# Rescheduling norm sums, FFN step order and weight loads across the SP, Pool, PE and DVE queues of the trunk kernel

A Trainium2 kernel in raw Bass, reviewed for correctness before it was run.

## The reference

~~~python
import math
import jax
import jax.numpy as jnp
from jax import lax
import numpy as np
D_MODEL = 1024
BATCH = 1
SEQ = 1024
DEPTH = 2
N_META = 16
HEAD_DIM = 128
HA = 4
HB = 4
DA = HA * HEAD_DIM
DB = HB * HEAD_DIM
CONV_WIDTH = 4
CHUNK = 64
Q_BLOCK = 128
W_IN_COLS = 4 * DA + 2 * HA + 3 * DB
SSM_WIDTH = D_MODEL
GROUP = 16
N_GROUPS = SSM_WIDTH // GROUP
STATE = 64
D_FF = int(math.ceil(8 * D_MODEL / 3 / 256)) * 256
N_EVEN = (DEPTH + 1) // 2
N_ODD = DEPTH // 2
EPS = 1e-6
kernel_name = "hybrid_deltanet_stickbreak_s5_trunk"
def rms_norm(x, w):
    xf = x.astype(jnp.float32)
    y = xf * lax.rsqrt(jnp.mean(xf * xf, axis=-1, keepdims=True) + EPS)
    return (y * w.astype(jnp.float32)).astype(x.dtype)
def gated_rms_norm(o, z, w):
    of = o.astype(jnp.float32)
    y = of * lax.rsqrt(jnp.mean(of * of, axis=-1, keepdims=True) + EPS) * w.astype(jnp.float32)
    return (y * jax.nn.silu(z.astype(jnp.float32))).astype(z.dtype)
def l2_normalize(t):
    return t * lax.rsqrt(jnp.sum(t * t, axis=-1, keepdims=True) + EPS)
def pad_seq(t, front, back):
    return jnp.pad(t, [(0, 0), (front, back)] + [(0, 0)] * (t.ndim - 2))
def causal_depthwise_conv(x, w):
    k_len = w.shape[0]
    return lax.conv_general_dilated(
        x, w[:, None, :], window_strides=(1,), padding=[(k_len - 1, 0)],
        dimension_numbers=("NWC", "WIO", "NWC"), feature_group_count=x.shape[-1])
def gated_delta_rule_chunked(q, k, v, g, beta):
    bsz, seq_len, n_h, dk = q.shape
    dv = v.shape[-1]
    n_chunks = seq_len // CHUNK
    def chunks(t):
        t = t.reshape((bsz, n_chunks, CHUNK, n_h) + t.shape[3:])
        return jnp.moveaxis(jnp.moveaxis(t, 1, 0), 3, 2)
    qc, kc, vc, gc, bc = chunks(q), chunks(k), chunks(v), chunks(g), chunks(beta)
    G = jnp.cumsum(gc, axis=-1)
    incl = jnp.tril(jnp.ones((CHUNK, CHUNK), dtype=bool))
    strict = jnp.tril(jnp.ones((CHUNK, CHUNK), dtype=bool), -1)
    diff = G[..., :, None] - G[..., None, :]
    decay = jnp.where(incl, jnp.exp(jnp.where(incl, diff, 0.0)), 0.0)
    kb = kc * bc[..., None]
    lower = jnp.where(strict, jnp.einsum("nbhid,nbhjd->nbhij", kb, kc) * decay, 0.0)
    eye = jnp.eye(CHUNK, dtype=lower.dtype)
    rhs = jnp.concatenate([vc * bc[..., None], kb * jnp.exp(G)[..., None]], axis=-1)
    sol = lax.linalg.triangular_solve(lower + eye, rhs, left_side=True, lower=True,
                                      unit_diagonal=True)
    u_c, w_c = sol[..., :dv], sol[..., dv:]
    qk = jnp.where(incl, jnp.einsum("nbhid,nbhjd->nbhij", qc, kc) * decay, 0.0)
    q_dec = qc * jnp.exp(G)[..., None]
    k_dec = kc * jnp.exp(G[..., -1:] - G)[..., None]
    g_last = jnp.exp(G[..., -1])
    def step(S, xs):
        qk_n, qd_n, kd_n, u_n, w_n, gl_n = xs
        v_new = u_n - jnp.einsum("bhck,bhkv->bhcv", w_n, S)
        o = jnp.einsum("bhck,bhkv->bhcv", qd_n, S) + jnp.einsum("bhij,bhjv->bhiv", qk_n, v_new)
        S = S * gl_n[..., None, None] + jnp.einsum("bhck,bhcv->bhkv", kd_n, v_new)
        return S, o
    S0 = jnp.zeros((bsz, n_h, dk, dv), dtype=qc.dtype)
    _, o = lax.scan(step, S0, (qk, q_dec, k_dec, u_c, w_c, g_last))
    o = jnp.moveaxis(jnp.moveaxis(o, 2, 3), 0, 1)
    return o.reshape(bsz, seq_len, n_h, dv)
def stick_breaking_attention(q, k, v):
    bsz, seq_len, n_h, dh = q.shape
    n_blocks = -(-seq_len // Q_BLOCK)
    lp = n_blocks * Q_BLOCK
    q, k, v = pad_seq(q, 0, lp - seq_len), pad_seq(k, 0, lp - seq_len), pad_seq(v, 0, lp - seq_len)
    scale = dh ** -0.5
    key_pos = jnp.arange(lp)
    def block(start):
        qb = lax.dynamic_slice_in_dim(q, start, Q_BLOCK, axis=1)
        z = jnp.einsum("bqhd,bkhd->bhqk", qb, k, preferred_element_type=jnp.float32) * scale
        causal = key_pos[None, :] < (start + jnp.arange(Q_BLOCK))[:, None]
        log_1m = jnp.where(causal, jax.nn.log_sigmoid(-z), 0.0)
        csum = jnp.cumsum(log_1m, axis=-1)
        log_w = jax.nn.log_sigmoid(z) + (csum[..., -1:] - csum)
        w = jnp.where(causal, jnp.exp(log_w), 0.0)
        return jnp.einsum("bhqk,bkhd->bqhd", w.astype(v.dtype), v)
    out = lax.map(block, jnp.arange(n_blocks) * Q_BLOCK)
    out = jnp.moveaxis(out, 0, 1).reshape(bsz, lp, n_h, dh)
    return out[:, :seq_len]
def deltanet_stickbreak_mixer(u, w_in, conv_w, a_log, dt_bias, out_norm, w_out):
    bsz, seq_len, _ = u.shape
    proj = u @ w_in
    qkv_a, z_a, b_a, a_a, qkv_b = jnp.split(
        proj, [3 * DA, 4 * DA, 4 * DA + HA, 4 * DA + 2 * HA], axis=-1)
    qkv_a = jax.nn.silu(causal_depthwise_conv(qkv_a, conv_w)).astype(jnp.float32)
    q_a, k_a, v_a = (t.reshape(bsz, seq_len, HA, HEAD_DIM) for t in jnp.split(qkv_a, 3, axis=-1))
    q_a = l2_normalize(q_a) * HEAD_DIM ** -0.5
    k_a = l2_normalize(k_a)
    beta = jax.nn.sigmoid(b_a.astype(jnp.float32))
    g = -jnp.exp(a_log.astype(jnp.float32)) * jax.nn.softplus(
        a_a.astype(jnp.float32) + dt_bias.astype(jnp.float32))
    front = CHUNK - N_META
    back = (-(seq_len + front)) % CHUNK
    o_a = gated_delta_rule_chunked(pad_seq(q_a, front, back), pad_seq(k_a, front, back),
                                   pad_seq(v_a, front, back), pad_seq(g, front, back),
                                   pad_seq(beta, front, back))[:, front:front + seq_len]
    o_a = gated_rms_norm(o_a, z_a.reshape(bsz, seq_len, HA, HEAD_DIM), out_norm)
    q_b, k_b, v_b = (t.reshape(bsz, seq_len, HB, HEAD_DIM) for t in jnp.split(qkv_b, 3, axis=-1))
    o_b = stick_breaking_attention(q_b, k_b, v_b)
    o = jnp.concatenate([o_a.reshape(bsz, seq_len, DA), o_b.reshape(bsz, seq_len, DB)], axis=-1)
    return o @ w_out
def s5_mixer(u, w_in, lam_re, lam_im, log_step, b_re, b_im, c_re, c_im, d_skip, w_glu):
    bsz, seq_len, _ = u.shape
    h = (u @ w_in).astype(jnp.float32)
    hg = h.reshape(bsz, seq_len, N_GROUPS, GROUP)
    lam_re = lam_re.astype(jnp.float32)
    lam_im = lam_im.astype(jnp.float32)
    dt = jnp.exp(log_step.astype(jnp.float32))[:, None]
    mag = jnp.exp(lam_re * dt)
    a_re = mag * jnp.cos(lam_im * dt)
    a_im = mag * jnp.sin(lam_im * dt)
    den = lam_re * lam_re + lam_im * lam_im
    f_re = ((a_re - 1.0) * lam_re + a_im * lam_im) / den
    f_im = (a_im * lam_re - (a_re - 1.0) * lam_im) / den
    b_re = b_re.astype(jnp.float32)
    b_im = b_im.astype(jnp.float32)
    bb_re = f_re[..., None] * b_re - f_im[..., None] * b_im
    bb_im = f_re[..., None] * b_im + f_im[..., None] * b_re
    bu_re = jnp.einsum("gpc,blgc->lbgp", bb_re, hg)
    bu_im = jnp.einsum("gpc,blgc->lbgp", bb_im, hg)
    a_re_l = jnp.broadcast_to(a_re, (seq_len, 1, N_GROUPS, STATE))
    a_im_l = jnp.broadcast_to(a_im, (seq_len, 1, N_GROUPS, STATE))
    def combine(e1, e2):
        ar1, ai1, br1, bi1 = e1
        ar2, ai2, br2, bi2 = e2
        return (ar1 * ar2 - ai1 * ai2, ar1 * ai2 + ai1 * ar2,
                ar2 * br1 - ai2 * bi1 + br2, ar2 * bi1 + ai2 * br1 + bi2)
    _, _, x_re, x_im = lax.associative_scan(combine, (a_re_l, a_im_l, bu_re, bu_im), axis=0)
    y = (jnp.einsum("gcp,lbgp->blgc", c_re.astype(jnp.float32), x_re)
         - jnp.einsum("gcp,lbgp->blgc", c_im.astype(jnp.float32), x_im))
    y = y.reshape(bsz, seq_len, SSM_WIDTH) + d_skip.astype(jnp.float32) * h
    y = jax.nn.gelu(y).astype(u.dtype)
    val, gate = jnp.split(y @ w_glu, 2, axis=-1)
    return val * jax.nn.sigmoid(gate)
def swiglu_ffn(x, w_gate, w_up, w_down):
    return (jax.nn.silu(x @ w_gate) * (x @ w_up)) @ w_down
def setup_inputs(seed: int = 0) -> dict:
    key = jax.random.key(seed)
    ks = jax.random.split(key, 32)
    f32 = jnp.float32
    def nrm(k, shape, scale):
        return jax.random.normal(k, shape, f32) * scale
    def gain(k, shape):
        return 1.0 + 0.02 * jax.random.normal(k, shape, f32)
    dt = jnp.exp(jax.random.uniform(ks[13], (N_EVEN, HA), f32, math.log(1e-3), math.log(1e-1)))
    lam_im0 = jnp.pi * jnp.arange(STATE, dtype=f32)
    return {
        "x": nrm(ks[0], (BATCH, SEQ, D_MODEL), 1.0),
        "meta_tokens": nrm(ks[1], (N_META, D_MODEL), 1.0),
        "norm_mix_pre": gain(ks[2], (DEPTH, D_MODEL)),
        "norm_mix_post": gain(ks[3], (DEPTH, D_MODEL)),
        "norm_ffn_pre": gain(ks[4], (DEPTH, D_MODEL)),
        "norm_ffn_post": gain(ks[5], (DEPTH, D_MODEL)),
        "ffn_w_gate": nrm(ks[6], (DEPTH, D_MODEL, D_FF), D_MODEL ** -0.5),
        "ffn_w_up": nrm(ks[7], (DEPTH, D_MODEL, D_FF), D_MODEL ** -0.5),
        "ffn_w_down": nrm(ks[8], (DEPTH, D_FF, D_MODEL), D_FF ** -0.5),
        "hyb_w_in": nrm(ks[9], (N_EVEN, D_MODEL, W_IN_COLS), D_MODEL ** -0.5),
        "hyb_conv_w": nrm(ks[10], (N_EVEN, CONV_WIDTH, 3 * DA), CONV_WIDTH ** -0.5),
        "dn_a_log": jnp.log(jax.random.uniform(ks[11], (N_EVEN, HA), f32, 1.0, 16.0)),
        "dn_dt_bias": dt + jnp.log(-jnp.expm1(-dt)),
        "dn_out_norm": gain(ks[12], (N_EVEN, HEAD_DIM)),
        "hyb_w_out": nrm(ks[14], (N_EVEN, DA + DB, D_MODEL), (DA + DB) ** -0.5),
        "ssm_w_in": nrm(ks[15], (N_ODD, D_MODEL, SSM_WIDTH), D_MODEL ** -0.5),
        "ssm_lambda_re": -0.5 + 0.01 * jax.random.normal(ks[16], (N_ODD, N_GROUPS, STATE), f32),
        "ssm_lambda_im": lam_im0 + 0.01 * jax.random.normal(ks[17], (N_ODD, N_GROUPS, STATE), f32),
        "ssm_log_step": jax.random.uniform(ks[18], (N_ODD, N_GROUPS), f32, math.log(1e-3), math.log(1e-1)),
        "ssm_b_re": nrm(ks[19], (N_ODD, N_GROUPS, STATE, GROUP), (2 * GROUP) ** -0.5),
        "ssm_b_im": nrm(ks[20], (N_ODD, N_GROUPS, STATE, GROUP), (2 * GROUP) ** -0.5),
        "ssm_c_re": nrm(ks[21], (N_ODD, N_GROUPS, GROUP, STATE), (2 * STATE) ** -0.5),
        "ssm_c_im": nrm(ks[22], (N_ODD, N_GROUPS, GROUP, STATE), (2 * STATE) ** -0.5),
        "ssm_d": nrm(ks[23], (N_ODD, SSM_WIDTH), 1.0),
        "ssm_w_glu": nrm(ks[24], (N_ODD, SSM_WIDTH, 2 * D_MODEL), SSM_WIDTH ** -0.5),
    }
def reference(x, meta_tokens, norm_mix_pre, norm_mix_post, norm_ffn_pre, norm_ffn_post,
              ffn_w_gate, ffn_w_up, ffn_w_down, hyb_w_in, hyb_conv_w, dn_a_log, dn_dt_bias,
              dn_out_norm, hyb_w_out, ssm_w_in, ssm_lambda_re, ssm_lambda_im, ssm_log_step,
              ssm_b_re, ssm_b_im, ssm_c_re, ssm_c_im, ssm_d, ssm_w_glu):
    bsz = x.shape[0]
    meta = jnp.broadcast_to(meta_tokens[None].astype(x.dtype), (bsz, N_META, x.shape[-1]))
    h = jnp.concatenate([meta, x], axis=1)
    for i in range(DEPTH):
        j = i // 2
        hn = rms_norm(h, norm_mix_pre[i])
        if i % 2 == 0:
            m = deltanet_stickbreak_mixer(hn, hyb_w_in[j], hyb_conv_w[j], dn_a_log[j],
                                          dn_dt_bias[j], dn_out_norm[j], hyb_w_out[j])
        else:
            m = s5_mixer(hn, ssm_w_in[j], ssm_lambda_re[j], ssm_lambda_im[j], ssm_log_step[j],
                         ssm_b_re[j], ssm_b_im[j], ssm_c_re[j], ssm_c_im[j], ssm_d[j], ssm_w_glu[j])
        h = h + rms_norm(m.astype(h.dtype), norm_mix_post[i])
        hn = rms_norm(h, norm_ffn_pre[i])
        f = swiglu_ffn(hn, ffn_w_gate[i], ffn_w_up[i], ffn_w_down[i])
        h = h + rms_norm(f, norm_ffn_post[i])
    return h[:, N_META:]
_drawn_inputs = setup_inputs
def setup_inputs(seed=0):
    import zlib
    import numpy as np
    out = dict(_drawn_inputs(seed))
    spreads = {}
    factors = {'norm_mix_post': 2.724,
     'norm_ffn_post': 3.451,
     'dn_out_norm': 5.081,
     'ssm_lambda_re': 200.0,
     'ssm_lambda_im': 30.296,
     'ssm_log_step': 33.28,
     'ssm_b_re': 41.288,
     'ssm_b_im': 41.872,
     'ssm_c_re': 41.576,
     'ssm_c_im': 41.632}
    for name, (base, spread) in spreads.items():
        noise = np.random.default_rng([zlib.crc32(name.encode()), seed]).standard_normal(out[name].shape)
        drawn = base * np.exp(spread * noise) if base else spread * noise
        out[name] = jnp.asarray(drawn.astype(out[name].dtype))
    for name, factor in factors.items():
        out[name] = (out[name] * factor).astype(out[name].dtype)
    return out
~~~

## The kernel before

This version passed the check below.

Parts that the change does not touch are left out, as marked.

~~~python
from contextlib import ExitStack
import numpy as np
import concourse.bass as bass
from concourse import mybir
F32 = mybir.dt.float32
F32R = mybir.dt.float32r
I32 = mybir.dt.int32
ALU = mybir.AluOpType
ACT = mybir.ActivationFunctionType
P = 128
N_META, SEQ, D = 16, 1024, 1024
T = N_META + SEQ
KT = D // P
HEADS = 4
HD = 128
EPS = 1e-6
D_FF = 2816
PAIRS = D_FF // (2 * P)
CUTS = [(0, 352), (352, 344), (696, 344)]
LATE_CUTS = [(N_META, 352 - N_META), (352, 344), (696, 344)]
CW = 352
BLOCKS = (T + P - 1) // P
TAIL = T - (BLOCKS - 1) * P
T_ROWS = BLOCKS * P
FRONT = T_ROWS - T
DQ, DK, DV, DZ, SQ, SK, SV = 0, 4, 8, 12, 16, 20, 24
N_PROJ = 28
FIRST_FILLED = 20
LEVEL_FILL = {(3, 1): 1, (4, 0): 1, (4, 1): 2, (5, 0): 1, (5, 1): 2, (6, 0): 1, (6, 1): 1, (1, 0): 1,
              (1, 1): 2, (2, 0): 1, (2, 1): 2, (3, 0): 1}
FIRST_BLOCK_FILL = {(1, 0): 2, (1, 1): 1, (2, 0): 1, (2, 1): 1, (3, 0): 1, (3, 1): 1}
LAST_LEVEL_FILL = {(4, 1): 2, (5, 0): 1, (5, 1): 2, (6, 0): 1, (6, 1): 2}
G_CH, STATE, CH = 16, 64, 8
N_GROUPS = D // G_CH
S_PAIRS = N_GROUPS // 2
NJ = T // CH
NY = SEQ // CH
FIRST_Y = NJ - NY
QP = 4
GPT = 8
SLOTS = 6
STREAM = [
# ... lines 43 to 52 left out
N_SLABS = sum(n * len(s) for _, n, s in STREAM)
(MIX_PRE, MIX_POST, FFN_PRE, FFN_POST), W_CONV, W_ONORM, A_LOG, DT_BIAS = (
    [0, 16, 32, 48], 64, 112, 113, 114)
N_SMALL = 115
C_ID, C_ONES, C_INCL, C_LEVEL, C_SEL, C_STRICT, C_SHIFT = [P * i for i in (0, 1, 2, 3, 10, 18, 19)]
N_CONST = P * 21
N_CONST_USED = P * 18
LEVELS = 7
HB = P // 2
S_LRE, S_LIM, S_LOG, S_BRE, S_BIM, S_CRE, S_CIM, S_D = 0, 32, 64, 96, 608, 1120, 1632, 2144
N_S5 = S_D + N_GROUPS
S5_EARLY_AT = 11100
TOEPLITZ_LAG = PAIRS - KT
B_BC, B_PHB, B_PHA, B_PR, B_MAG8, B_D = 0, 256, 384, 456, 528, 532
N_TAB = 540
A_WIN, A_PH, A_WOUT = 0, 1024, 2176
A_TOEPLITZ = 3200
N_SET_A, N_SET, N_SET_ALL = 2176, 3200, A_TOEPLITZ + GPT * P
MAG8_AT = 18900
LAGS = 2 * CH - 1
TWO_PI_A = 6.28125
TWO_PI_B = float(np.float32(0.00193500518798828125))
TWO_PI_C = float(2 * np.pi - TWO_PI_A - TWO_PI_B)
GATE_GROUPS = len(CUTS)
GROUPS_BEFORE = {"gates": 0, "in_proj": 3, "w_out_a": 87, "w_out_b": 93, "ssm_in": 111, "glu_a": 135, "glu_b": 147}
# ... lines 78 to 80 left out
V_AT = 4
HEAD_GROUPS = [(i + 4) // 4 for i in range(BLOCKS)]
def value_group(hd):
    return 0 if hd == 0 else hd * 3 + (hd - 1) * sum(HEAD_GROUPS) + sum(HEAD_GROUPS[0:V_AT + 1])
def turn_group(g):
    hd, i = divmod(g, BLOCKS)
    return 3 + hd * (3 + sum(HEAD_GROUPS)) + sum(HEAD_GROUPS[0:i]) + (3 if i > V_AT and hd < HEADS - 1 else 0)
GATE_DVE = 3
BUILD_MARKS = 25
# ... lines 90 to 126 left out
DN_WORDS = 16 * 512 + 12
def dn_views(carve):
    v = {"rows": carve(0, T_ROWS), "cols": carve(T_ROWS, BLOCKS, HEADS), "state": carve(1188, 512)}
    for s in range(2):
# ... lines 131 to 133 left out
        for i, x in enumerate(("ss", "ecol", "gl")):
            v[s][x] = carve(at + 512 * 16 + 4 * i, 4)
        pair = lambda i, half: carve(at + 512 * i + 256 * half, HEADS, HB)
        v[s]["x"], v[s]["xt"] = pair(9, 0), pair(9, 1)
        v[s]["m"] = [pair(11, half) for half in range(2)]
        v[s]["p"] = pair(12, 0)
        v[s]["kd"], v[s]["kd_off"] = pair(14, 0), pair(14, 1)
    at = 1700 + 2 * DN_WORDS
    v["rk"], v["rq"], v["cap"] = carve(at, 512), carve(at + 512, 512), carve(at + 1024, P)
    return v
LEVELS_OF = [4] + [LEVELS] * (BLOCKS - 1)
# ... lines 145 to 152 left out
def level_fill(n, lev, part):
    if n == 0:
        return FIRST_BLOCK_FILL[lev, part]
    if n == 1 and (lev, part) < (1, 1):
        return 1
    if n == BLOCKS - 1 and (lev, part) > (4, 0):
        return LAST_LEVEL_FILL[lev, part]
    return LEVEL_FILL[lev, part]
# ... lines 161 to 253 left out
def trunk(nc, xT, wstream, small_in, const_in, s5_in, outT):
    with ExitStack() as ctx:
        def sb(name, shape, dt=F32):
            return ctx.enter_context(nc.sbuf_tensor(name, shape, dt))
        def sem(name):
            return ctx.enter_context(nc.semaphore(name))
        resid = [nc.dram_tensor(f"resid{i}", (P, KT, T), F32, kind="Internal").ap() for i in range(3)]
        proj = nc.dram_tensor("proj", (N_PROJ, P, T_ROWS), F32, kind="Internal").ap()
        s5_u = nc.dram_tensor("s5_u", (KT, CH, P, NJ), F32, kind="Internal").ap()
        s5_y = nc.dram_tensor("s5_y", (KT, P, GPT * NY), F32, kind="Internal").ap()
        s5_tab = nc.dram_tensor("s5_tab", (P, KT + 1, N_TAB), F32, kind="Internal").ap()
        s5_set = nc.dram_tensor("s5_set", (KT, P, N_SET_ALL), F32, kind="Internal").ap()
        s5_k = nc.dram_tensor("s5_k", (G_CH, KT, GPT, LAGS * G_CH), F32, kind="Internal").ap()
        x_hi = sb("x_hi", [P, KT, T], F32R)
        x_lo = sb("x_lo", [P, KT, T], F32R)
        with ExitStack() as shared:
            place = lambda name, size: shared.enter_context(nc.sbuf_tensor(name, [P, size], F32))
# ... lines 271 to 283 left out
        AREA = 19264
# ... lines 285 to 294 left out
        psum = ctx.enter_context(nc.psum_tensor("psum", [P, 8, 512], F32))
# ... lines 296 to 343 left out
        sk = {k: sem("sb_" + k) for k in (
            "loaded0", "loaded1", "stay_masked", "beta_masked", "z", "stay", "beta", "w", "w_t", "wt_sb", "o", "o_hi", "o_lo")}
        gu_done = sem("gu_done")
        silu_done = sem("silu_done")
# ... lines 348 to 363 left out
        U_BUFS = len(s5_u_in)
# ... lines 365 to 377 left out
        DOWN_BANKS = 3
# ... lines 379 to 399 left out
        def last_reader(name, i, slot):
# ... lines 401 to 405 left out
            if name == "ssm_in":
                return group_done, GROUPS_BEFORE[name] + (3 * slot + 15 if i else 8 + slot + 1)
            if name == "w_out_b" or (name == "glu_b" and i == 1):
                return group_done, GROUPS_BEFORE[name] + i * 18 + 12 + slot + 1
            at = GROUPS_BEFORE[name] + i * 12
# ... lines 411 to 415 left out
        def _(sp):
# ... lines 417 to 420 left out
            def load_phases(m):
                s = m % 2
                sp.dma_start(z["a"][s][:, A_PH:N_SET_A], s5_set[m][:, A_PH:N_SET_A]).then_inc(s5[f"a_loaded{s}"], 16)
            def load_out_weights(m, s):
                sp.dma_start(z["b"][s], s5_set[m][:, N_SET_A:N_SET_ALL]).then_inc(s5[f"b_loaded{s}"], 16)
            def load_u(m):
# ... lines 427 to 438 left out
                             s5_y[m].rearrange("(r c) (g j) -> (c g) r j", r=CH, g=GPT)
                             ).then_inc(s5["y_loaded"], 16)
            def copy_toeplitz(m):
                sp.wait_ge(s5["k_stored"], (m + 2) * (16 * CH))
                for t in range(CH):
                    sp.dma_start(s5_set[m][t * G_CH:t * G_CH + G_CH, A_TOEPLITZ:N_SET_ALL].rearrange("c (g w) -> c g w", g=GPT),
                                 s5_k[:, m, :, t * G_CH:t * G_CH + P]).then_inc(s5["t_stored"], 16)
            def s5_first_loads(m):
                load_phases(m)
                load_out_weights(m, m)
                load_u(m)
            def s5_tile(m):
                s = m % 2
                if m + 4 < KT:
                    sp.wait_ge(s5["v"], m + 1)
                    load_win(m + 4)
                if m + 2 < KT:
                    sp.wait_ge(s5["x"], m + 1)
                    load_phases(m + 2)
                if m:
                    load_y(m - 1)
                if m + 2 < KT:
                    sp.wait_ge(s5["y"], m + 1)
                    load_out_weights(m + 2, s)
                if m and m + 3 < KT:
                    load_u(m + 3)
            sp.dma_start(const[:, 0:2 * P], const_in[:, 0:2 * P]).then_inc(params_loaded, 16)
            sp.dma_start(small[:], small_in).then_inc(params_loaded, 16)
            for c in (1, 2):
                a, n = CUTS[c]
                sp.dma_start(first_h[c][:, :, 0:n], xT[:, :, a:a + n]).then_inc(first_loaded[c], 16)
            for at, end in ((C_INCL, C_LEVEL), (C_SEL, N_CONST_USED)):
                sp.dma_start(const[:, at:end], const_in[:, at:end]).then_inc(zeros_written, 16)
            masks = lambda x: x.rearrange("p (l c) -> p l c", c=P)
            for half, r in enumerate(half_rows):
                cols = slice(HB * half, HB * half + HB)
                at, end = C_LEVEL, C_LEVEL + P * (LEVELS - 1)
                sp.dma_start(masks(const[r, at:end])[:, :, 0:HB], masks(const_in[r, at:end])[:, :, cols]
                             ).then_inc(zeros_written, 16)
                sp.dma_start(const[r, end:end + HB], const_in[r, C_ID:C_ID + P][:, cols]).then_inc(zeros_written, 16)
            def by_channel(name, slab):
                return slab.rearrange("(g c) w -> c g w", g=GPT) if name[0:3] == "glu" else slab
            for name, count, slots in STREAM:
                base = first_slab(name)
                def load(i, name=name, slots=slots, base=base, js=range(SLOTS)):
                    for j, slot in list(enumerate(slots))[js.start:js.stop]:
                        n = base + i * len(slots) + j
                        sp.wait_ge(split_done, n + 1)
                        sp.dma_start(stage[:, slot % 2, :], by_channel(name, wstream[n])
                                     ).then_inc(stage_loaded[slot % 2], 16)
# ... lines 489 to 528 left out
        def _(pool):
            for _i in range(2):
                pool.sem_inc(split_done, 1)
            last_of = {}
            def split(name, slots, i, before):
                for j, slot in enumerate(slots):
# ... lines 535 to 537 left out
                    n = first_slab(name) + i * len(slots) + j
                    pool.wait_ge(stage_loaded[h], (use + 1) * 16)
                    if before is not None:
                        pool.wait_ge(*last_reader(before, i - 1, slot))
                    elif slot in last_of:
                        pool.wait_ge(*last_reader(*last_of[slot], slot))
                    if name == "glu_a" and j == 3:
                        pool.wait_ge(s5["x"], KT)
                    if name == "in_proj" and before is None and j in (1, 2):
                        pool.wait_ge(x_ready, 4 if j == 1 else 6)
                    per_block = lambda w: w.rearrange("p (k c) -> p k c", c=P)
                    if name == "ssm_in":
                        per_block = lambda w: w.rearrange("p (k c g) -> p k c g", c=G_CH, g=GPT)
                        src = stage[:, h, :].rearrange("p (k g c) -> p k c g", c=G_CH, g=GPT)
                        ones_block = ones.rearrange("p (a c g) -> p a c g", a=1, c=G_CH).to_broadcast([P, KT, G_CH, GPT])
                    else:
                        src, ones_block = per_block(stage[:, h, :]), all_ones
                    pool.tensor_tensor(per_block(w_hi[:, slot, :]), src, ones_block, ALU.mult).then_inc(high_split, 1)
                    pool.wait_ge(high_split, n + 1)
                    pool.tensor_tensor(per_block(w_lo[:, slot, :]), src, per_block(w_hi[:, slot, :]).bitcast(F32),
                                       ALU.subtract).then_inc(split_done, 1)
            all_ones = ones.rearrange("p (a c) -> p a c", a=1).to_broadcast([P, KT, P])
            pool.wait_ge(params_loaded, 32)
            def mask_diagonals():
                sv = sb_views(carve)
                for g in range(HEADS * BLOCKS):
                    q0, nq, nk = query_block(g % BLOCKS)
                    stay, beta = sv["stay"][g % 2][0:nq, q0:nk], sv["beta"][g % 3][0:nq, q0:nk]
                    pool.wait_ge(sk["stay"], g + 1)
                    pool.affine_select(stay, stay, [[-1, nq]], ALU.is_gt, 1.0, base=0, channel_multiplier=1
                                       ).then_inc(sk["stay_masked"], 1)
                    pool.wait_ge(sk["beta"], g + 1)
                    pool.affine_select(beta, beta, [[-1, nq]], ALU.is_gt, 0.0, base=0, channel_multiplier=1
                                       ).then_inc(sk["beta_masked"], 1)
            for name, count, slots in STREAM:
                if name == "w_out_b":
                    mask_diagonals()
                split(name, slots, 0, None)
                if count == 2:
                    split(name, slots, 1, name)
                elif count > 2:
                    with pool.Fori(1, count) as i:
                        split(name, slots, i, name)
                for slot in slots:
                    last_of[slot] = (name, count - 1)
        @block.tensor
        def _(pe):
            mm = pe.matmul
            def gemm(out, slot, k, xk, cut, first, last, hi=x_hi, lo=x_lo):
                a, n = cut
                wk = slice(k * P, k * P + P)
                mm(out[:, 0:n], w_hi[:, slot, wk], hi[:, xk, a:a + n], start=first, stop=False)
                mm(out[:, 0:n], w_hi[:, slot, wk], lo[:, xk, a:a + n], start=False, stop=False)
                return mm(out[:, 0:n], w_lo[:, slot, wk], hi[:, xk, a:a + n], start=False, stop=last)
            def tile_groups(name, i, group0, js=None):
                _, slots = slots_of(name)
                for j, slot in list(enumerate(slots))[js or slice(None)]:
                    pe.wait_ge(split_done, split_value(name, i, j))
                    for c, cut in enumerate(CUTS):
                        g = group0 + (i * len(slots) + j) * len(CUTS) + c
                        pe.wait_ge(group_free, g + 1)
# ... lines 599 to 618 left out
            def cut_groups(name, i, group0, c, places):
                _, slots = slots_of(name)
                for p in places:
# ... lines 622 to 626 left out
                    last.then_inc(group_done, 1)
            def glu_groups(name, i, item, pair, c, parts=(0, 1)):
                _, slots = slots_of(name)
                for v in parts:
                    pe.wait_ge(split_done, split_value(name, i, 2 * pair + v))
                    if v == 0:
                        pe.wait_ge(glu_mul, item + 1)
                    for k in range(KT):
                        last = gemm(glu_bank(item, v), slots[2 * pair + v], k, k, LATE_CUTS[c], k == 0, k == KT - 1)
                    last.then_inc(group_done, 1)
            def norm_sum(r, c, m):
                n = cuts_of(r)[c][1]
                e = norm_event(r, c, m)
                sums, sq = sums_of(r, c), first_sq[c] if r == 0 else sq_halves
                if r == 0:
                    if c == 2:
                        pe.wait_ge(nm_normed, 2)
                elif r == 4 and c == 2:
                    pe.wait_ge(act_f32, 12 * PAIRS + 1)
                elif r == 4 and c:
                    pe.wait_ge(nm_resid, 2 * (3 * (r - 1) + c))
                elif r and not m:
                    pe.wait_ge(nm_normed, 2 * (3 * r + c))
                elif r:
# ... lines 651 to 654 left out
                for k in range(planes):
                    if k % 4 == 0 and not folded(r):
                        pe.wait_ge(nm_square, 2 * e + k // 4 + 1)
                    last = mm(sums[:, 0:n], ones, sq[k // 4][:, k % 4, 0:n], start=(k == 0), stop=(k == planes - 1))
# ... lines 659 to 674 left out
            def ffn(layer, r):
                name = f"ffn{layer}"
                base = layer * PAIRS
                def hidden(i, c, f, piece=None, between=None):
                    pe.wait_ge(split_done, split_value(name, i, 2 * f + 1))
                    step = (base + i) * 6 + 2 * c + f
                    pe.wait_ge(act_f32, step + 1)
                    for s in (2 * f, 2 * f + 1):
                        if s % 2 and between is not None:
                            norm_sum(*between)
                        if s == 0 and piece is not None:
                            last = halved_gemm(bank[s], s, cuts_of(r)[c], piece)
                            continue
                        for k in range(KT):
                            last = gemm(bank[s], s, k, k, cuts_of(r)[c], k == 0, k == KT - 1)
                    last.then_inc(gu_done, 1)
                def down(i, c):
                    pe.wait_ge(act_ready, (base + i) * 6 + 2 * c + 2)
                    for m in range(KT):
                        if m % 4 == 0:
                            pe.wait_ge(split_done, split_value(name, i, 4 + m // 4))
                        pe.wait_ge(down_free, (base + i) * 24 + c * 8 + m + 1)
                        b = bank[4 + (8 * c + m) % DOWN_BANKS]
                        slot = 4 + m // 4
                        for kk in range(2):
                            last = gemm(b, slot, kk * 4 + m % 4, kk, cuts_of(r)[c], kk == 0, kk == 1, act_hi, act_lo)
                        last.then_inc(down_done, 1)
                def pair(i):
                    for c in range(3):
                        hidden(i, c, 0)
                        hidden(i, c, 1)
                end = PAIRS - 1
                hidden(0, 0, 0, 3 * r)
                norm_sum(r, 2, 0)
                hidden(0, 0, 1)
                hidden(0, 1, 0, 3 * r + 1)
                hidden(0, 1, 1, between=(r, 2, 1))
                down(0, 0)
                hidden(0, 2, 0, 3 * r + 2)
                hidden(0, 2, 1)
                down(0, 1)
                down(0, 2)
                with pe.Fori(1, end - 1) as i:
                    for c in range(3):
                        hidden(i, c, 0)
                        if layer == 0 and c == 1:
                            build_turn(i - 1, 0)
                        hidden(i, c, 1)
                        if layer == 0 and c == 1:
                            build_turn(i - 1, 1)
                    if layer == 0:
                        build_k(i - 1)
                    for c in range(3):
                        down(i, c)
                pair(end - 1)
                down(end - 1, 0)
                down(end - 1, 1)
                hidden(end, 0, 0)
                hidden(end, 0, 1)
                down(end - 1, 2)
                hidden(end, 1, 0)
                down(end, 0)
                hidden(end, 1, 1)
                norm_sum(r + 1, 0, 0)
                hidden(end, 2, 0)
                down(end, 1)
                if r + 1 < 4:
                    norm_sum(r + 1, 0, 1)
                hidden(end, 2, 1)
                norm_sum(r + 1, 1, 0)
                down(end, 2)
                if r + 1 == 4:
                    norm_sum(4, 2, 0)
            pe.wait_ge(params_loaded, 32)
            for c in range(3):
                norm_sum(0, c, 1)
            pe.wait_ge(group_free, 6)
            first_group("gates", 3, 0)
# ... lines 753 to 847 left out
            def dn_level_up(n, lev):
# ... lines 849 to 858 left out
                if lev == LEVELS - 1:
                    low, high = half_rows
                    for h in range(HEADS):
                        last = mm(o[low, h, :], w["p"][high, h, :], h4(w["u"])[high, h, HB:P], start=True, stop=True)
                if lev < end and lev < LEVELS - 2:
                    for h in range(HEADS):
                        for r in half_rows:
# ... lines 866 to 994 left out
            def sb_out(g):
# ... lines 996 to 998 left out
                if g > 1:
                    pe.wait_ge(sk["o_lo"], g - 1)
                for j in range(i + 1):
                    w = min(P, nk - j * P)
                    last = mm(bank[6 + g % 2][:, 0:nq], sv["vt"][hd % 2][0:w, j * P:j * P + P],
                              sv["wt"][g % 2][0:w, j, 0:nq], start=(j == 0), stop=(j == i))
                last.then_inc(sk["o"], 1)
            pe.wait_ge(group_free, 6 + GATE_GROUPS + len(CUTS) * N_PROJ)
            sb_values(0)
            sb_scores(0)
            sb_scores(1)
            for g in range(HEADS * BLOCKS):
                sb_turn(g)
                if g + 2 < HEADS * BLOCKS:
                    sb_scores(g + 2)
                sb_out(g)
                if g % BLOCKS == V_AT and g // BLOCKS < HEADS - 1:
                    sb_values(g // BLOCKS + 1)
            pe.wait_ge(dn["out"], 2)
            pe.wait_ge(sk["o_lo"], HEADS * BLOCKS)
            tile_groups("w_out_a", 0, GROUPS_BEFORE["w_out_a"])
            g0 = GROUPS_BEFORE["w_out_b"]
            cut_groups("w_out_b", 0, g0, 0, range(6))
            for c in (1, 2):
                cut_groups("w_out_b", 0, g0, c, (0, 1))
                norm_sum(1, c - 1, 0)
                cut_groups("w_out_b", 0, g0, c, (2, 3, 4, 5))
                norm_sum(1, c - 1, 1)
            ffn(0, 1)
            def ssm_piece(i, c, tiles=range(4)):
                for j in tiles:
                    pe.wait_ge(split_done, split_value("ssm_in", i, j))
                    g = GROUPS_BEFORE["ssm_in"] + 12 * i + 4 * c + j
                    pe.wait_ge(group_free, g + 1)
                    if (i, j) == (0, 0):
                        halved_gemm(bank[4 * c % 6], 0, CUTS[c], 6 + c).then_inc(group_done, 1)
                        continue
                    for k in range(KT):
                        last = gemm(bank[(4 * c + j) % 6], j, k, k, CUTS[c], k == 0, k == KT - 1)
                    last.then_inc(group_done, 1)
            def ssm_late(hs):
                for h in hs:
                    j, c = divmod(h, 3)
                    if c == 0:
                        pe.wait_ge(split_done, split_value("ssm_in", 1, j))
                    if h > 1:
                        pe.wait_ge(group_free, 6 + GROUPS_BEFORE["ssm_in"] + 12 + h - 1)
                    for k in range(KT):
                        last = gemm(bank[6 + h % 2], j, k, k, CUTS[c], k == 0, k == KT - 1)
                    last.then_inc(group_done, 1)
            ssm_piece(0, 0, (0, 1))
            norm_sum(2, 1, 1)
            ssm_piece(0, 0, (2,))
            norm_sum(2, 2, 0)
            ssm_piece(0, 0, (3,))
            ssm_piece(0, 1, (0,))
            norm_sum(2, 2, 1)
            ssm_piece(0, 1, (1, 2, 3))
            ssm_piece(0, 2)
# ... lines 1058 to 1120 left out
            s5_outputs(5)
            pe.wait_ge(group_free, 6 + GROUPS_BEFORE["glu_a"])
            glu_steps((2,), range(0, 2))
            s5_states(7)
            s5_outputs(6)
            glu_steps((2,), range(2, 4))
            pe.wait_ge(s5["v_read"], KT + 1)
            glu_steps((0, 1), range(0, 4))
            s5_outputs(KT - 1)
            glu_steps((0, 1, 2), range(4, 6))
            pe.wait_ge(s5["y_sb"], KT + 1)
            glu_steps((5,), range(0, 6))
            glu_steps((0, 1, 2, 5), range(6, 7))
            glu_steps((0, 1, 2), range(7, 8))
            for t in range(3, 5):
                glu_groups("glu_a", 0, t, t // 3, t % 3)
            glu_steps((5,), range(7, 8))
            for t in range(9):
                glu_groups("glu_b", 0, 6 + t, t // 3, t % 3)
            for c in range(3):
                for pair in range(3):
                    item = 15 + 3 * c + pair
                    glu_groups("glu_b", 1, item, pair, c)
                    if c and pair != 1:
                        norm_sum(3, c - 1, pair // 2)
            ffn(1, 3)
        @block.scalar
        def _(act):
            A = nc.scalar.activation
            eps_col = sb_eps[:, 0:1]
            ch = Chain(act, act_chain_sem)
            stream_in = [xT, xT, resid[0], resid[1], resid[2]]
            stream_out = [None, resid[0], resid[1], resid[2], outT]
            def norm_load(r, c):
                a, n = cuts_of(r)[c]
                if r == 4 and c == 2:
                    act.wait_ge(nm_stored[0], 16 * 7)
                elif r == 0:
                    pass
                elif c == 2:
                    act.wait_ge(x_ready, 2 * (3 * r + 1))
                elif r > 0:
                    act.wait_ge(x_ready, 2 * (3 * (r - 1) + (3 if c == 0 else 2)))
                act.dma_start(nv["h"][c % 2][:, :, 0:n], stream_in[r][:, :, a:a + n]).then_inc(nm_loaded[c % 2], 16)
            def norm_square(r, c, m):
                a, n = cuts_of(r)[c]
                e = norm_event(r, c, m)
# ... lines 1168 to 1170 left out
                x = first_h[c][:, :, 0:n] if r == 0 else nv["h"][c % 2][:, :, 0:n] if m else acc[:, :, a:a + n]
                if r == 0 and c == 2:
                    act.wait_ge(nm_sum, 1)
                elif r:
                    act.wait_ge(nm_sum, e)
                for half in range(2):
                    ks = slice(4 * half, 4 * half + 4)
                    if r and not m:
                        act.wait_ge(*acc_complete(r, c, half))
                    elif r:
# ... lines 1181 to 1241 left out
            def conv_tiles(i):
                for s in range(4):
# ... lines 1244 to 1253 left out
                    proj_store(u, s)
            def plain_tiles(tiles, func, scale=1.0):
                for u in tiles:
                    i, s = divmod(u, 4)
                    par = s % 2
# ... lines 1259 to 1343 left out
            def filled_evac(group):
# ... lines 1345 to 1347 left out
                g = GATE_GROUPS + 3 * u + c
                if c == 0 and tile > 1:
                    act.wait_ge(proj_stored[u % 2], 16 * (1 + u // 2))
                act.wait_ge(group_done, g + 1)
# ... lines 1352 to 1356 left out
            def filled_evac_at(n, lev):
                if n and lev in (1, 4):
                    filled_evac(len(CUTS) + 2 + 2 * (n - 1) + lev // 4)
            act.wait_ge(cols_done, 1)
# ... lines 1361 to 1532 left out
            for g in range(HEADS * BLOCKS):
                sb_evac(g)
                if g + 2 < HEADS * BLOCKS:
                    sb_gates(g + 2)
                    if (g + 2) % BLOCKS == BLOCKS - 1 and g // BLOCKS < HEADS - 2:
                        act.wait_ge(proj_stored[1], 16 * (1 + N_PROJ // 2))
                        load_head(g // BLOCKS + 2)
                sb_high(g)
                if g in (1, 2):
                    dn_high(g - 1)
                if g % BLOCKS == V_AT and g // BLOCKS < HEADS - 1:
                    sb_value_evac(g // BLOCKS + 1)
            act.wait_ge(sk["o_lo"], HEADS * BLOCKS)
            norm_load(1, 0)
            norm_load(1, 1)
# ... lines 1548 to 1579 left out
            def ffn(layer, r):
                base = layer * PAIRS
                gate, f = ffn_views(carve)
                def step(i, st, first=False):
                    a, n = cuts_of(r)[st // 2]
                    at = (base + i) * 6 + st
# ... lines 1586 to 1601 left out
                def store_build(m):
# ... lines 1603 to 1605 left out
                    for t in range(CH):
                        act.dma_start(s5_k[:, m, :, t * G_CH:t * G_CH + G_CH],
                                      zb["k"][t * G_CH:t * G_CH + G_CH].rearrange("p (g c) -> p g c", g=GPT)
                                      ).then_inc(s5["k_stored"], 16)
                step(0, 0, True)
                norm_root(r, 2, 0)
                step(0, 1, True)
                norm_square(r, 2, 1)
                step(0, 2, True)
                norm_store(r, 2)
                norm_root(r, 2, 1)
# ... lines 1617 to 1621 left out
                for st in (3, 4, 5):
                    step(0, st, True)
                if layer == 0:
                    act.sem_inc(s5["win"], 1)
# ... lines 1626 to 1629 left out
                    with act.Fori(1, end - 1) as i:
                        for st in range(6):
                            step(i, st)
                            if st in (2, 3):
                                build_win(i - 1, st - 2)
                        store_build(i - 1)
                        load_tab(i)
                    for st in range(3):
                        step(end - 1, st)
                    act.wait_ge(s5["set_stored"], 16 * KT + 16)
                    act.wait_ge(s5["k_stored"], 16 * CH * (KT + 1))
# ... lines 1641 to 1645 left out
                    for st in range(3, 6):
                        step(end - 1, st)
                else:
                    norm_load(r + 1, 0)
                    norm_load(r + 1, 1)
                    with act.Fori(1, end) as i:
                        for st in range(6):
                            step(i, st)
                for st in (0, 1, 2):
                    step(end, st)
                norm_square(r + 1, 0, 0)
                step(end, 3)
                norm_root(r + 1, 0, 0)
                step(end, 4)
                if r + 1 == 4:
                    norm_store(4, 0)
                    norm_square(4, 1, 0)
                    norm_load(4, 2)
                    step(end, 5)
                    norm_root(4, 1, 0)
                    norm_square(4, 2, 0)
# ... lines 1667 to 1674 left out
                norm_high(r + 1, 0)
                step(end, 5)
                norm_root(r + 1, 1, 0)
                norm_square(r + 1, 1, 1)
# ... lines 1679 to 1692 left out
            def ssm_late_evac(hs):
                for h in hs:
                    j, c = divmod(h, 3)
                    a, n = CUTS[c]
                    g = GROUPS_BEFORE["ssm_in"] + 12 + h
                    if c == 0 and j > 1:
                        act.wait_ge(u_moved[j % 2], 16)
                    act.wait_ge(group_done, g + 1)
# ... lines 1701 to 1811 left out
        def _(dve):
            V = nc.vector
# ... lines 1814 to 2234 left out
            def sb_low(g):
                q0, nq, _ = query_block(g % BLOCKS)
                dve.wait_ge(sk["o_hi"], g + 1)
                V.tensor_tensor(x_lo[:, HEADS + g // BLOCKS, q0:q0 + nq], bank[6 + g % 2][:, 0:nq],
                                x_hi[:, HEADS + g // BLOCKS, q0:q0 + nq].bitcast(F32), sub).then_inc(sk["o_lo"], 1)
            sb_weights(0)
            sb_weights(1)
# ... lines 2242 to 2255 left out
            def ffn(layer, r):
                base = layer * PAIRS
                gate, f = ffn_views(carve)
                def step_product(i, st):
                    n = cuts_of(r)[st // 2][1]
                    at = (base + i) * 6 + st
                    dve.wait_ge(silu_done, at + 1)
                    V.tensor_tensor(f[st % 2][:, 0:n], gate[st % 2][:, 0:n], bank[2 * (st % 2) + 1][:, 0:n], mul
                                    ).then_inc(act_f32, 1)
                def step_low(i, st):
                    a, n = cuts_of(r)[st // 2]
                    at = (base + i) * 6 + st
                    dve.wait_ge(act_high, at + 1)
                    V.tensor_tensor(act_lo[:, st % 2, a:a + n], f[st % 2][:, 0:n],
                                    act_hi[:, st % 2, a:a + n].bitcast(F32), sub).then_inc(act_ready, 1)
                def step(i, st):
                    step_product(i, st)
                    step_low(i, st)
                def add_down(i, c, first=False, tiles=range(KT)):
                    a, n = cuts_of(r)[c]
                    for m in tiles:
                        dve.wait_ge(down_done, (base + i) * 24 + 8 * c + m + 2)
                        o, src = acc[:, m, a:a + n], bank[4 + (8 * c + m) % DOWN_BANKS][:, 0:n]
                        last = V.tensor_copy(o, src) if first else V.tensor_tensor(o, o, src, add)
                        last.then_inc(down_free, 1)
                end = PAIRS - 1
                step_product(0, 0)
                norm_low(r, 1)
                step_low(0, 0)
                norm_post_scale(r, 2, 0)
                norm_post_add(r, 2, 0)
                step(0, 1)
                norm_post_scale(r, 2, 1)
                norm_post_add(r, 2, 1)
                square_fold(r, 2, 1)
                step(0, 2)
                norm_pre(r, 2)
                norm_low(r, 2)
                step(0, 3)
                dve.wait_ge(down_free, base * 24 + DOWN_BANKS + KT)
                for st in (4, 5):
                    step(0, st)
                for c in (1, 2):
                    add_down(0, c, True)
                if layer == 0:
                    for x in zb["cc"]:
                        ch(V.memset(x, 0.0))
                    ch.sync()
                    with dve.Fori(1, end - 1) as i:
                        ch.enter(i, 1, BUILD_MARKS)
                        for st in range(6):
                            step(i, st)
                            if st == 0:
                                build_in(i - 1)
                            if st == 1:
                                build_out(i - 1)
                            if st == 2:
                                build_phases(i - 1)
                            if st == 5:
                                build_k(i - 1)
                        for c in range(3):
                            add_down(i, c)
                    ch.leave(end - 2)
                else:
                    with dve.Fori(1, end - 1) as i:
                        for st in range(6):
                            step(i, st)
                        for c in range(3):
                            add_down(i, c)
                for st in range(6):
                    step(end - 1, st)
                add_down(end - 1, 0)
                add_down(end - 1, 1)
                step(end, 0)
                step(end, 1)
                add_down(end - 1, 2)
                step(end, 2)
                add_down(end, 0)
                step(end, 3)
                norm_post(r + 1, 0)
                step_product(end, 4)
                add_down(end, 1, tiles=range(0, 2))
                step_low(end, 4)
                add_down(end, 1, tiles=range(2, KT))
                if r + 1 == 4:
                    step(end, 5)
                    add_down(end, 2, tiles=range(0, 3))
                    norm_post_scale(4, 1, 0)
                    add_down(end, 2, tiles=range(3, 6))
                    norm_post_add(4, 1, 0)
                    add_down(end, 2, tiles=range(6, KT))
                    norm_post_scale(4, 1, 1)
                    norm_post_add(4, 1, 1)
                    norm_post(4, 2)
                    return
                norm_pre(r + 1, 0)
                step(end, 5)
                add_down(end, 2, tiles=range(0, 3))
                norm_low(r + 1, 0, (0,))
                add_down(end, 2, tiles=range(3, 6))
                norm_low(r + 1, 0, (1,))
                add_down(end, 2, tiles=range(6, KT))
                norm_post(r + 1, 1)
            zb = s5_build_views(carve, A1)
# ... lines 2360 to 2445 left out
            LOWS_BEHIND = {5: (0, 1), 6: (2, 3), 7: (4, 5, 6, 7)}
# ... lines 2447 to 2476 left out
def kernel(**inputs):
# ... lines 2478 to 2539 left out
    aps = [nc.dram_tensor(k, a.shape, F32, kind="ExternalInput").ap() for k, a in arrays.items()]
    out = nc.dram_tensor("outT", (P, KT, SEQ), F32, kind="ExternalOutput").ap()
# ... lines 2542 to 2546 left out
~~~

## The change

The change fills idle time at the phase seams. On the tensor engine each of the norm sums (r, 1, 1), (r, 2, 0) and (r, 2, 1) moves one GEMM later, so the first FFN matmuls run while the squares are still being made. On the vector engine the first two down-projection tiles are added while the scalar engine rounds the last activation of a pair. SP fetches the next S5 input before the output weights, and Pool starts splitting the second output-projection weights only when attention has finished.

~~~diff
--- before.py
+++ after.py
@@ -458,11 +458,12 @@
                 if m:
                     load_y(m - 1)
                 if m + 2 < KT:
                     sp.wait_ge(s5["y"], m + 1)
-                    load_out_weights(m + 2, s)
                 if m and m + 3 < KT:
                     load_u(m + 3)
+                if m + 2 < KT:
+                    load_out_weights(m + 2, s)
             sp.dma_start(const[:, 0:2 * P], const_in[:, 0:2 * P]).then_inc(params_loaded, 16)
             sp.dma_start(small[:], small_in).then_inc(params_loaded, 16)
             for c in (1, 2):
                 a, n = CUTS[c]
@@ -571,8 +572,9 @@
                                        ).then_inc(sk["beta_masked"], 1)
             for name, count, slots in STREAM:
                 if name == "w_out_b":
                     mask_diagonals()
+                    pool.wait_ge(sk["o_lo"], HEADS * BLOCKS)
                 split(name, slots, 0, None)
                 if count == 2:
                     split(name, slots, 1, name)
                 elif count > 2:
@@ -703,13 +705,13 @@
                     for c in range(3):
                         hidden(i, c, 0)
                         hidden(i, c, 1)
                 end = PAIRS - 1
-                hidden(0, 0, 0, 3 * r)
-                norm_sum(r, 2, 0)
-                hidden(0, 0, 1)
+                hidden(0, 0, 0, 3 * r, between=(r, 1, 1))
+                hidden(0, 0, 1, between=(r, 2, 0))
                 hidden(0, 1, 0, 3 * r + 1)
-                hidden(0, 1, 1, between=(r, 2, 1))
+                hidden(0, 1, 1)
+                norm_sum(r, 2, 1)
                 down(0, 0)
                 hidden(0, 2, 0, 3 * r + 2)
                 hidden(0, 2, 1)
                 down(0, 1)
@@ -1022,9 +1024,10 @@
             for c in (1, 2):
                 cut_groups("w_out_b", 0, g0, c, (0, 1))
                 norm_sum(1, c - 1, 0)
                 cut_groups("w_out_b", 0, g0, c, (2, 3, 4, 5))
-                norm_sum(1, c - 1, 1)
+                if c == 1:
+                    norm_sum(1, 0, 1)
             ffn(0, 1)
             def ssm_piece(i, c, tiles=range(4)):
                 for j in tiles:
                     pe.wait_ge(split_done, split_value("ssm_in", i, j))
@@ -1140,9 +1143,9 @@
             for c in range(3):
                 for pair in range(3):
                     item = 15 + 3 * c + pair
                     glu_groups("glu_b", 1, item, pair, c)
-                    if c and pair != 1:
+                    if c and (pair == 0 or (c, pair) == (1, 2)):
                         norm_sum(3, c - 1, pair // 2)
             ffn(1, 3)
         @block.scalar
         def _(act):
@@ -2277,8 +2280,15 @@
                         dve.wait_ge(down_done, (base + i) * 24 + 8 * c + m + 2)
                         o, src = acc[:, m, a:a + n], bank[4 + (8 * c + m) % DOWN_BANKS][:, 0:n]
                         last = V.tensor_copy(o, src) if first else V.tensor_tensor(o, o, src, add)
                         last.then_inc(down_free, 1)
+                def steps_and_first_down(i):
+                    for st in range(5):
+                        step(i, st)
+                    step_product(i, 5)
+                    add_down(i, 0, tiles=range(0, 2))
+                    step_low(i, 5)
+                    add_down(i, 0, tiles=range(2, KT))
                 end = PAIRS - 1
                 step_product(0, 0)
                 norm_low(r, 1)
                 step_low(0, 0)
@@ -2317,15 +2327,12 @@
                             add_down(i, c)
                     ch.leave(end - 2)
                 else:
                     with dve.Fori(1, end - 1) as i:
-                        for st in range(6):
-                            step(i, st)
-                        for c in range(3):
+                        steps_and_first_down(i)
+                        for c in (1, 2):
                             add_down(i, c)
-                for st in range(6):
-                    step(end - 1, st)
-                add_down(end - 1, 0)
+                steps_and_first_down(end - 1)
                 add_down(end - 1, 1)
                 step(end, 0)
                 step(end, 1)
                 add_down(end - 1, 2)
~~~

## The check

The check is the build for the chip, then a run in the instruction-level simulator with its race detector on. The run must end, and the outputs must be finite and agree with the reference within bounds. The ways it can end:

A. it passes
B. a data race: two accesses to the same memory (SBUF, PSUM or DRAM) that nothing orders, a PSUM bank conflict among them
C. a semaphore race: a wait that different increments can meet, or an increment or clear that is not ordered with a wait and can change what the wait sees
D. deadlock or hang: instructions wait on each other for ever, whether the build finds the cycle, the simulator stops, or the run times out
E. NaN or inf turns up in an output or on the way
F. wrong values: finite, but they differ from the reference by more than the check allows
G. a read of memory that was never written or still holds another tile's data, or an access out of bounds
H. the build refuses the kernel: no space, an operand or instruction that the hardware rules do not allow, or a check of the builder such as low-precision accumulation
I. the chip stops the program with an error

## The review, before the run

**Pool wait on `o_lo`.** `pool.wait_ge(sk["o_lo"], HEADS * BLOCKS)` follows `mask_diagonals()`, Pool's last contribution to attention. DVE alone increments `o_lo`, 36 times in all. PE already waits for the same value before `w_out_a`, whose split comes earlier in GROUPS_BEFORE order. No cycle is seen.

**SP order.** `load_out_weights(m + 2, s)` stays behind `sp.wait_ge(s5["y"], m + 1)`, so its buffer is still free. PE runs states(m+3) before outputs(m+2), as in `s5_states(7)` then `s5_outputs(6)`. Loading u(m+3) first therefore matches the order of use. The wait inside `load_u` is not shown, but states(m+3) needs that load before outputs(m+2) in any case.

**DVE `steps_and_first_down`.**
- `step_product(i, 5)` implies that PE has finished `hidden(i, 2, 1)`. Then, of the activation steps, `down(i, 0)` needs only `act_ready` +2, already given by step 1. Three down banks cover tiles 0 and 1, so DVE does not wait on itself.
- `step_low(i, 5)` still precedes `down(i, 2)`.
- `down_free` is still incremented in the order c = 0, 1, 2.
- `f[1]` is not overwritten between product and low.
- `acc` read-after-write is ordered through `down_free`, PE and `down_done`.

**Order and count of sums.** PE still runs (r,0,0), (r,0,1), (r,1,0), (r,1,1), (r,2,0), (r,2,1). `nm_sum >= e` therefore keeps its meaning and `sq_halves` is reused safely. The glu condition yields (3,0,0), (3,0,1), (3,1,0), and (3,1,1) now sits in `ffn`. No sum is lost or doubled.

**Deadlock.** The s=0 product needs `x_ready` of cut 0, which must not depend on sum (r,1,1). Normal order gives high and low of cut 0 before root (r,1,1). The `act_f32` wait of `hidden(0, 0, 1)` needs only products of the earlier layer. `hidden(0, 1, 0)` needs product 0, which follows the sum. This looks sound.

**PSUM banks at the seam into the FFN: least trust.** `hidden` waits for `split_done`, `act_f32` and, through `halved_gemm`, presumably `x_ready`. It has no visible wait on `group_free` or `glu_mul`. The earlier version was gated by the sums:
- Banks 0 and 1 were written after sum (r,1,1).
- Banks 2 and 3 were written after sum (r,2,0). That sum needs `acc` complete for cut 2, hence every evacuation.

Now bank 0 is written before sum (r,1,1), and bank 2 before sum (r,2,0).

Layer 1: assume `glu_bank` rotates over three pairs of banks. The last items 21, 22 and 23 then use banks 0/1, 2/3 and 4/5. Item 23 waits for `glu_mul >= 24`; with three initial credits that proves products only up to item 20.
- Bank 0 needs item 21's product before `x_ready` of (3,0). DVE's low of cut 0 may well stand before that product.
- Bank 2 needs item 22's product before sum (3,1,1). It may well come after `norm_post(3, 1)`.

Layer 0: the last six w_out_b groups are 105 to 110. If banks go by g % 6, group 108 sits in bank 0 and group 110 in bank 2.
- The evacuation of 108 must precede high and low of (1,0).
- The evacuation of 110 must precede the square of (1,1,1).

No visible line orders these four pairs. Elapsed time probably separates them, but a race detector asks for an ordering. The Trainium skill (PSUM — Partial Sum Buffer) says that a TensorE write and a ScalarE or VectorE access in one bank and quadrant at once is a collision error, so this overlap must be guarded.

**Numerics and build.** The same operations run on the same operands, with no new shape or dtype. Sums presumably use a bank outside 0 to 6, and each accumulation group closes before the sum is issued.

Chances: A 0.42, B 0.46, C 0.01, D 0.06, E 0.01, F 0.02, G 0.01, H 0.01, I 0.00.

Forecast: B

## The result

The version failed with a data race.

~~~text
PsumBankConflict: PSUM bank conflict (core 0): PE WRITE(psum) and the earlier Activation READ(psum) both use PSUM bank 0, partitions 0-31, and nothing orders them: the earlier instruction is Activation instruction #647 and engine PE is only synchronized with Activation instructions through #645. Two engines may not access one 2048-byte PSUM bank within the same 32-partition quadrant at the same time, reads included and whether or not their bytes overlap (here partitions 0-127 on Activation and 0-127 on PE): the bank is one single-ported RAM per partition and the hardware does not arbitrate. On trn2 the NEFF runs to completion and NRT reports TRAINIUM_NC_ERROR_TYPE_PSUM_COLLISION (NRT_EXEC_COMPLETED_WITH_ERR, code 1004), a colliding read can return corrupted data and a colliding Activation or DVE write is mostly dropped; measured for every pairing of a PE write, an Activation read or write and a DVE read or write in one block, clean across quadrants and across banks. Order the two with a semaphore wait, or put them on different banks. (neuron-cc's scheduler fences such pairs, in a pass concourse does not run; Tile serializes the accesses to each PSUM bank.)
Prior Instruction I-13445 : ACT Activation wait:S[group_done]>=106 out=[dt.float32@area_set+6936:[[19264, 128], [1, 344]]] in=[dt.float32@psum_set:[[4096, 128], [1, 344]], 0, 1, 0] func=ActivationFunctionType.Copy  update:S[group_free]++1
Current Instruction I-5618 :  PE Matmult wait:S[nm_high]>=7 out=[dt.float32@psum_set:[[4096, 128], [1, 352]]] in=[dt.float32r@x_hi_set:[[8320, 128], [1, 352]], dt.float32r@w_hi_set:[[6144, 128], [1, 128]]] start_tensor_calc=True stop_tensor_calc=False tile_size=(128, 128) tile_position=(0, 0) 
~~~

## The repair

A later version passed the same check. Against the failing version:

~~~diff
--- before.py
+++ after.py
@@ -700,18 +700,22 @@
                         slot = 4 + m // 4
                         for kk in range(2):
                             last = gemm(b, slot, kk * 4 + m % 4, kk, cuts_of(r)[c], kk == 0, kk == 1, act_hi, act_lo)
                         last.then_inc(down_done, 1)
                 def pair(i):
                     for c in range(3):
                         hidden(i, c, 0)
                         hidden(i, c, 1)
                 end = PAIRS - 1
+                if layer == 0:
+                    pe.wait_ge(group_free, 6 + GROUPS_BEFORE["w_out_b"] + 12 + 4)
+                else:
+                    pe.wait_ge(glu_mul, 3 + 23)
                 hidden(0, 0, 0, 3 * r, between=(r, 1, 1))
                 hidden(0, 0, 1, between=(r, 2, 0))
                 hidden(0, 1, 0, 3 * r + 1)
                 hidden(0, 1, 1)
                 norm_sum(r, 2, 1)
                 down(0, 0)
                 hidden(0, 2, 0, 3 * r + 2)
                 hidden(0, 2, 1)
                 down(0, 1)
~~~

## Why

**The fault.** The change moves norm sum (r, 1, 1) behind the first FFN matmul, and that sum's wait had also been guarding PSUM bank 0. In layer 0 the call after the last output-projection groups became:

`if c == 1:` / `norm_sum(1, 0, 1)`

and sum (1, 1, 1) now enters through

`hidden(0, 0, 0, 3 * r, between=(r, 1, 1))`

Inside `hidden`, `if s % 2 and between is not None:` places the sum before bank 1. The bank 0 GEMM at s == 0 is therefore issued first.

**The reader.** The message's ACT instruction waits for `group_done` >= 106 and adds one to `group_free`. With `act.wait_ge(group_done, g + 1)` used elsewhere, it evacuates group 105. GROUPS_BEFORE["w_out_b"] is 93, and 93 + 12 = 105 is the first group of the last cut. Its width of 344 agrees. So place 0 of cut 2 lies in bank 0.

**The writer.** It is a PE matmul of 352 columns that starts a group in bank 0 and waits for `nm_high` >= 7. The width is that of cut 0, and 7 fits 2 * 3 + 1 for piece 3 * r = 3 with r = 1. This is the s == 0 GEMM of `hidden(0, 0, 0, ...)` in layer 0.

**The missing order.** `group_done` orders PE's group 105 before ACT's read. Nothing orders that read before PE's next write.

If `cut_groups` waits as `tile_groups` does (`pe.wait_ge(group_free, g + 1)`), the last group, 110, waits for 111. Six of those are credits, so the wait proves 105 evacuations, groups 0 to 104. Groups 105 to 110 stay unproved by it. The tool says that PE is synchronized with ACT through #645, and the read is #647.

**Why the earlier version passed.** `norm_sum(1, 1, 1)` stood before `ffn(0, 1)`. PE then waited, directly or through a fold of them, for ACT's squares of (1, 1, 1). ACT runs in order, and the earlier version passed, so the evacuation of group 105 evidently stands before those squares in ACT's queue. Bank 2 lost one cover in the same way (sum (r, 1, 1) still precedes its write, and whether that is enough is not shown): sum (r, 2, 0) used to precede `hidden(0, 0, 1)`, and now sits between its banks 2 and 3.

**The repair.** Every added line concerns this kind of fault. Layer 0 waits for `group_free` >= 6 + 93 + 12 + 4 = 115, that is 109 evacuations, groups 0 to 108. If places 0 to 3 lie in banks 0 to 3, this covers all four banks that `hidden` writes. Layer 1 waits for `glu_mul` >= 26. With three credits that means items 0 to 22, where item 23's own wait of 24 proves only items 0 to 20.

These are real waits on the reader's completion, so they cure the fault and do not merely silence the check. The deferred sums stay where the change put them. The SP order, the Pool wait on `o_lo` and the DVE helper `steps_and_first_down` are untouched by the repair and passed with it, so they are not the cause.

**Not settled.** The run stopped in layer 0 at bank 0. Whether bank 2 there, or banks 0 and 2 in layer 1, would also have been reported is not run. Which wait brings PE up to #645 is not shown. In layer 0 a threshold smaller by one would cover bank 2's group and leave bank 3 to the sums; this is not run.

## On a chip

It could do harm on a chip: the Trainium skill (PSUM — Partial Sum Buffer) says that a TensorE write and a ScalarE read in one bank and quadrant at once raise `PSUM_COLLISION`, end the run with status 1004, and mostly give the reader wrong data. From the code, a matmul that ran before the read would also replace group 105's result before it was copied out. Whether the two meet in time on a chip is not shown.

## The review in hindsight

The review was right, and the deciding step was its section on PSUM banks. It asked what the moved sums had been proving and found "Now bank 0 is written before sum (r,1,1), and bank 2 before sum (r,2,0)", with no wait on `group_free` or `glu_mul` in `hidden`.

Two details were off, both marked as guesses in that section and both resting on lines left out above. It put group 108 in bank 0 ("If banks go by g % 6"), while the message shows group 105 there. It took the GEMM's gate to be `x_ready`, while the message shows that its first matmul waits for `nm_high`.

One real weakness: for layer 1 it counted credits against waits, but for layer 0 it named the last six groups without showing that count. The line `pe.wait_ge(group_free, 6 + GATE_GROUPS + len(CUTS) * N_PROJ)` shows six credits, and `tile_groups` shows a wait of g + 1. If `cut_groups` follows that pattern, that wait leaves groups 105 to 110 all unproved whatever the bank order. Whether the norm waits cover any of them rests on ACT lines left out, but that count would have supported a wider margin than 0.46 against 0.42.

## What to carry to other kernels

When a wait moves later in a queue, list everything it was proving, including banks it never names. Here a norm sum's waits were also the only proof that an earlier evacuation had left bank 0. At a seam between phases, take the last credit wait of the old phase, subtract the initial credits, and see which evacuations it leaves unproved. For each bank that the new phase writes, check that some wait already passed, direct or through a chain, proves the old reader's completion; one wait may cover several banks.
